# A change to a kernel

A Trainium2 kernel in raw Bass. Each change is traced through the code before it is run; then its result is given, and at the end why.

## The inputs

From the reference program:

~~~python
D_MODEL = 1024
BATCH = 1
SEQ = 512
DEPTH = 1
DEC_BATCH = 8
DEC_SEQ = 4
PAST_LEN = 256
PAGE_SIZE = 128
D_RNN = D_MODEL
RNN_BLOCKS = 16
RNN_BLOCK_W = D_RNN // RNN_BLOCKS
CONV_W = 4
LRU_C = 8.0
N_HEADS = 8
HEAD_DIM = 64
ATT_W = N_HEADS * HEAD_DIM
IDX_HEADS = 8
IDX_DIM = 64
TOPK_MAX = 256
QBLOCK = 128
N_BUCKETS = 32
MAX_DISTANCE = 128
D_FF = ((-(-8 * D_MODEL // 3) + 255) // 256) * 256
P_DIM = 256
EPS = 1e-6
IN_WIDTHS = (D_RNN, D_RNN, ATT_W, ATT_W, ATT_W, IDX_HEADS * IDX_DIM, IDX_DIM, IDX_HEADS, D_MODEL, D_MODEL)
D_IN = sum(IN_WIDTHS)
kernel_name = 'hybrid_rglru_dsa_decoder_step'
~~~

The reference program's inputs, by name, type and shape:

~~~text
x_prompt: float32 [1, 512, 1024]
x_sample: float32 [8, 4, 1024]
p_prompt: float32 [1, 1, 512, 256]
p_sample: float32 [1, 8, 4, 256]
cache_k: float32 [1, 20, 128, 8, 64]
cache_v: float32 [1, 20, 128, 8, 64]
cache_idx_k: float32 [1, 20, 128, 64]
state_rglru_h: float32 [1, 8, 1024]
state_conv: float32 [1, 8, 3, 1024]
page_table: int32 [8, 2]
rel_bias: float32 [32, 8]
norm_mix: float32 [1, 1024]
w_in: float32 [1, 1024, 6216]
conv_w: float32 [1, 4, 1024]
conv_b: float32 [1, 1024]
w_rg_a: float32 [1, 16, 64, 64]
b_rg_a: float32 [1, 1024]
w_rg_x: float32 [1, 16, 64, 64]
b_rg_x: float32 [1, 1024]
lru_lambda: float32 [1, 1024]
w_rnn_out: float32 [1, 1024, 1024]
w_att_out: float32 [1, 512, 1024]
w_o: float32 [1, 1024, 1024]
norm_ffn: float32 [1, 1024]
w_ffn_gate: float32 [1, 1024, 2816]
w_ffn_up: float32 [1, 1024, 2816]
w_ffn_down: float32 [1, 2816, 1024]
norm_ple: float32 [1, 1024]
w_ple_gate: float32 [1, 1024, 1024]
w_ple_proj: float32 [1, 256, 1024]
norm_final: float32 [1024]
~~~

## The kernel

This version passes the check below. Parts that the changes do not touch are left out, as marked.

~~~python
from contextlib import ExitStack
import numpy as np
import concourse.bass as bass
from concourse import mybir
F32 = mybir.dt.float32
F32R = mybir.dt.float32r
I32 = mybir.dt.int32
ALU = mybir.AluOpType
ACT = mybir.ActivationFunctionType
P = 128
D = 1024
DC = D // P
SEQ = 512
NB = 8
NJ = 4
NS = NB * NJ
T = SEQ + NS
HT = T // 2
TT = SEQ // P
NH = 8
HD = 64
ATT = NH * HD
HP = NH // 2
PG = 128
NPG = 2
PAST = NPG * PG
SK = PAST + NS
DFF = 2816
FC = DFF // P
PD = 256
EPS = 1e-6
TOPK_P = SEQ // 4
TOPK_S = (PAST + NJ) // 4
# ... lines 34 to 36 left out
MASKED = -3.0e38
TAKEN = -3.4e38
TAKEN_BELOW = -3.3e38
PAD = -3.2e38
OFF = -1.0e30
RING = 4
UC = 8
CW = 4
EXT = CW - 1 + SEQ + NB * (CW - 1 + NJ)
EO = EXT - (CW - 1)
EH = EO // 2
S0 = SEQ + CW - 1
ST = CW - 1 + NJ
FA = 12
FFN_HALVES = ((0, FA), (FA, FC - FA))
R_MIX, R_FFN, R_PLE, R_FIN, R_CW, R_CB, R_BA, R_BX, R_LAM, R_SC, R_SH = 0, 1, 2, 3, 4, 8, 9, 10, 11, 12, 36
NR = 44
C_CP, C_CS, C_HP, C_HS, NC = 0, 3, 27, 28, 36
W_AT = dict(xr=0, gr=D, q=2 * D, k=2 * D + ATT, v=2 * D + 2 * ATT, iq=2 * D + 3 * ATT,
            ik=2 * D + 4 * ATT, ga=2 * D + 4 * ATT + HD + NH, gb=3 * D + 4 * ATT + HD + NH)
def plan_tiles():
    def w_in(kind, j, cols=P):
        return (kind, j, [("w_in", 0, DC, W_AT[kind] + P * j, cols, "h", 0)])
    def square(kind, j, weight, operand, chunks=DC):
        return (kind, j, [(weight, 0, chunks, P * j, P, operand, 0)])
    tiles = [w_in("iq", j) for j in range(HP)] + [w_in("ik", 0, HD + NH)]
    for kind in ("q", "k", "v"):
        tiles += [w_in(kind, j) for j in range(HP)]
    tiles.append(w_in("xr", 0))
    for c in range(DC):
        tiles += [w_in("xr", c + 1)] * (c + 1 < DC) + [w_in("gr", c)]
    for j in range(DC):
        tiles += [w_in("ga", j), square("rnn", j, "w_rnn_out", "y")]
# ... lines 70 to 76 stand in the diff
        half = fn // 2
# ... lines 78 to 83 stand in the diff
UNITS = [(t, k, u) for t, (_, _, us) in enumerate(TILES) for k, u in enumerate(us)]
FIRST = {}
for _n, (_t, _k, _u) in enumerate(UNITS):
    FIRST.setdefault(TILES[_t][:2] if TILES[_t][0] != "down" else ("down", TILES[_t][1], UNITS[_n][2][1] >= FA), _n)
FIRST_TILE = {}
for _t, (_k, _j, _u) in enumerate(TILES):
    FIRST_TILE.setdefault(_k, _t)
NTH = {}
# ... lines 92 to 127 left out
def hybrid_decoder_step(nc, a, o):
# ... lines 129 to 131 left out
    def place(name, shape, dt=F32, over=None, plus=0):
        size = 4 * int(np.prod(shape[1:]))
        if over is None:
            spot[name] = free[0]
            free[0] += (size + 31) // 32 * 32
        else:
            spot[name] = spot[over] + plus
        assert spot[name] + size <= 229344, (name, spot[name] + size - 229344)
        return nc.alloc_sbuf_tensor_at(name, shape, dt, offset=spot[name])
# ... lines 141 to 154 left out
    score = [None] + [place(f"score{i}", [P, P * (i + 1)]) for i in range(1, TT)]
    score_s = place("score_s", [NS, SK + 8])
# ... lines 157 to 159 left out
    prmT = place("prmT", [P, DC, NR])
# ... lines 161 to 165 left out
    top8 = place("top8", [P, 8])
# ... lines 167 to 177 left out
    relb = place("relb", [NBUCK, NH], F32, "act_lo", 24064)
# ... lines 179 to 182 left out
    rs_s = place("rs_s", [P, 2, SK], F32, "act_hi", 4096)
    sel = place("sel", [NS, 2, P], F32, "act_hi", 6400)
    selT = place("selT", [P, 2, NS], F32, "act_hi", 7424)
# ... lines 186 to 192 stand in the diff
    pts = place("pts", [P, NPG, 2, P], F32, "act_lo", 12032)
    ptn = place("ptn", [NS, 2, P], F32, "act_lo", 14080)
    ps_s = place("ps_s", [P, 2, SK], F32, "act_lo", 15104)
    qbd = place("qbd", [P, NB, HP, NS], F32, "act_hi", 13312)
    bias_s = place("bias_s", [P, SK], F32, "ikw")
    bias_n = place("bias_n", [P, NJ], F32, "ikw", 1152)
    bd = place("bd", [P, DC, 2, P], F32, "iqT")
    line = 4 * (EXT + 5)
    xe = [place(f"xe{i}", [P, EXT], F32, "x", line * i) for i in range(2)]
    xc = [place(f"xc{i}", [P, EO], F32, "x", line * (2 + i)) for i in range(2)]
# ... lines 203 to 205 left out
    stO = place("stO", [P, DC, NC], F32, "x", line * 7)
# ... lines 207 to 217 left out
    pp = place("pp", [P, DC, T], F32, "qT")
    sqacc = place("sqacc", [P, T], F32, "iqT")
    sqt = [place(f"sqt{i}", [P, T], F32, "iqT", 2176 * (1 + i)) for i in range(2)]
    rb = place("rb", [P, T], F32, "iqT", 2176 * 3)
# ... lines 222 to 225 left out
    x_d = nc.dram_tensor("x_saved", [P, DC * T], F32, kind="Internal").ap()
    ctx = ExitStack()
    with ctx:
        def sem(name):
            return ctx.enter_context(nc.semaphore(name))
        def sems(name, n):
            return [sem(f"{name}{i}") for i in range(n)]
        w_loaded = sems("w_loaded", RING)
        w_hi, w_lo, w_used = sem("w_hi"), sem("w_lo"), sem("w_used")
        tile_read = sems("tile_read", 2)
        aux_done, aux_read = sem("aux_done"), sems("aux_read", 2)
        x_in, prm_in, page_in, idxp_in = sems("x_in", TT + 1), sem("prm_in"), sem("page_in"), sem("idxp_in")
        small_in, bd_in, bias_in = sem("small_in"), sem("bd_in"), sem("bias_in")
        kpg_in, th_in, p_in, x_back = sems("kpg_in", 2), sems("th_in", 2), sem("p_in"), sem("x_back")
        ik_dup, lines_saved, x_saved = sem("ik_dup"), sem("lines_saved"), sem("x_kept")
        out_done, ktok_out = sem("out_done"), sems("ktok_out", 2)
        ident_ok, ones_ok, pool_const = sem("ident_ok"), sem("ones_ok"), sem("pool_const")
        dve_step, pool_step, act_step = sem("dve_step"), sem("pool_step"), sem("act_step")
        sq_done, rstd_v, rstd_a, diag_ok = sem("sq_done"), sem("rstd_v"), sem("rstd_a"), sem("diag_ok")
        n_t, n_hi, n_lo_v, n_lo_p = sem("n_t"), sem("n_hi"), sem("n_lo_v"), sem("n_lo_p")
# ... lines 246 to 252 stand in the diff
        xc_ok, q_lru, sqrt_ok, u_ok, hs_ok = sem("xc_ok"), sem("q_lru"), sem("sqrt_ok"), sem("u_ok"), sem("hs_ok")
        yt_ok, y_hi, y_lo = sem("yt_ok"), sem("y_hi"), sem("y_lo")
        tm_ok, exp_ok, p_ok, tr_done = sem("tm_ok"), sem("exp_ok"), sem("p_ok"), sem("tr_done")
        pT_ok, pv_done, o_hi, o_lo = sem("pT_ok"), sem("pv_done"), sem("o_hi"), sem("o_lo")
        m_t, m_hi, m_lo, p_hi_ok = sem("m_t"), sem("m_hi"), sem("m_lo"), sem("p_hi_ok")
        f_hi, f_lo, xf_ok, fs_v, fs_a = sem("f_hi"), sem("f_lo"), sem("xf_ok"), sem("fs_v"), sem("fs_a")
        def tiles_of(kind):
            return [t for t, (k, _, _) in enumerate(TILES) if k == kind]
        def acc(t):
            s = 2 * (t % 2)
            return psD[:, s:s + 2, 0:HT]
        def two(ap):
            return ap.rearrange("p (a b) -> p a b", a=2)
        def seqs(ap):
            return ap.rearrange("p (b c) -> p b c", c=ST)
        def bank(job):
            return psX[AUX[job] % 2]
        def got_tile(eng, t):
            eng.wait_ge(w_used, LAST_UNIT[t] + 1)
# ... lines 272 to 275 left out
        def read_tile(ins, t):
            return ins.then_inc(tile_read[t % 2], 1)
        def job_read(eng, job):
            n = AUX[job]
            eng.wait_ge(aux_read[n % 2], n // 2 + 1)
        def tile_is_read(eng, kind, j, last=False):
# ... lines 282 to 286 left out
        def x_is_new(eng, k, c):
            if k == 0:
                tile_is_read(eng, "wo", c)
            elif k == 1:
                tile_is_read(eng, "down", c, True)
# ... lines 292 to 297 stand in the diff
        def _(sp):
            def load(n):
                if n >= len(UNITS):
                    return
                _, _, (w, r0, rc, c0, cc, _, _) = UNITS[n]
                if n >= RING:
                    sp.wait_ge(w_lo, n - RING + 1)
                src = a[w][0, P * r0:P * (r0 + rc), c0:c0 + cc].rearrange("(c p) n -> p c n", p=P)
                sp.dma_start(wraw[:, n % RING, 0:rc, 0:cc], src).then_inc(w_loaded[n % RING], 16)
# ... lines 307 to 318 left out
            sp.dma_start(prm[R_CW:R_CW + CW, :], a["conv_w"][0]).then_inc(prm_in, 16)
# ... lines 320 to 331 left out
                    for r in range(2):
                        sp.dma_start(idxp[:, NPG * b + g, r, :], src).then_inc(idxp_in, 16)
# ... lines 334 to 345 stand in the diff
            job_read(sp, "ik")
            sp.dma_start(o["idx_k_prompt"][0, 0].rearrange("(t p) d -> p t d", p=P),
# ... lines 348 to 350 left out
            for n in range(9, 13):
                load(n)
            sp.wait_ge(lines_saved, 16)
            sp.wait_ge(ik_dup, 16)
            for g in range(NB // 2):
                for jj in range(NJ):
# ... lines 357 to 359 left out
                    sp.dma_start(rows, lines_d[:, 0, LMAX - jj:LMAX - jj + NJ]).then_inc(bias_in, 16)
# ... lines 361 to 400 left out
            for h in range(NH):
# ... lines 402 to 409 left out
                if h == 1:
                    job_read(sp, "st_a")
                    job_read(sp, "st_b")
                    sp.dma_start(o["conv_prompt"][0, 0], orow[C_CP:C_CS, :]).then_inc(out_done, 16)
                    sp.dma_start(o["conv_sample"][0].rearrange("b i d -> (b i) d"), orow[C_CS:C_HP, :])\
                        .then_inc(out_done, 16)
                    sp.dma_start(o["h_prompt"][0], orow[C_HP:C_HS, :]).then_inc(out_done, 16)
# ... lines 417 to 441 left out
            sp.wait_ge(x_saved, 16)
        @block.scalar
        def _(act):
            sc = nc.scalar
            steps = [0]
            def link(ins):
                steps[0] += 1
                ins.then_inc(act_step, 1)
                act.wait_ge(act_step, steps[0])
            def round_weights(n):
                if n >= len(UNITS):
                    return
                _, _, (_, _, rc, _, cc, _, _) = UNITS[n]
                act.wait_ge(w_loaded[n % RING], 16 * (n // RING + 1))
                if n >= RING:
                    act.wait_ge(w_used, n - RING + 1)
                sc.copy(whi[:, n % RING, 0:rc, 0:cc], wraw[:, n % RING, 0:rc, 0:cc]).then_inc(w_hi, 1)
            def norm_hi(k, c):
                act.wait_ge(n_t, DC * k + c + 1)
                if k and c == 0:
                    act.wait_ge(w_used, h_last[k])
                sc.copy(h_hi[:, c, :], nbuf[c % 4][:]).then_inc(n_hi, 1)
            def root(dst, src, signal):
                sc.activation(dst, src, ACT.Sqrt).then_inc(signal, 1)
# ... lines 466 to 492 left out
            for c in range(2, DC):
                if c % 2:
                    round_weights(c // 2)
                norm_hi(0, c)
            job_read(act, "prm")
            link(sc.activation(lru[:, 0, :], prmT[:, :, R_LAM], ACT.Abs))
            sc.activation(lru[:, 1, :], lru[:, 0, :], ACT.Exp, scale=-1.0).then_inc(lru_a, 1)
            n = 0
            for t in tiles_of("iq"):
                got_tile(act, t)
                act.wait_ge(diag_ok, 2)
# ... lines 504 to 510 stand in the diff
                        read_job(sc.copy(dst, bank(("iks", k))), ("iks", k))
            t = tiles_of("ik")[0]
            got_tile(act, t)
            link(sc.copy(two(ikw[0:HD + NH, :]), acc(t)[0:HD + NH]))
            read_tile(sc.copy(two(ik2[0:HD, :]), acc(t)[0:HD]), t)
            round_weights(n + RING)
            n += 1
            def index_relu(s):
                got_job(act, ("idx", s))
                if s >= 2:
                    act.wait_ge(idx_acc, s - 1)
# ... lines 522 to 533 left out
            def value_rows(t):
                rows = P if t < TT else NS
                got_job(act, ("vout", t))
                dst = vtok[:, t, :] if t < TT else vtok_s[:]
                read_job(sc.copy(dst, bank(("vout", t))[0:rows, :]), ("vout", t))
            def past_keys(b):
                for g in range(NPG):
                    got_job(act, ("kts", b, g))
                    if b >= 2 and g == 0:
                        act.wait_ge(slogit_b, b - 1)
                    dst = kts[b % 2][:, :, PG * g:PG * (g + 1)]
                    src = bank(("kts", b, g))[:].rearrange("p (m s) -> p m s", s=PG)
                    read_job(sc.copy(dst, src), ("kts", b, g))
            for kind, dst, scale in (("q", qT, HD ** -0.5), ("k", kT, 1.0), ("v", vT, 1.0)):
                for t in tiles_of(kind):
# ... lines 549 to 552 left out
                    if kind == "v":
                        if j == 0:
                            act.wait_ge(x_saved, 16)
# ... lines 556 to 558 left out
                        elif j == 2:
                            key_rows(TT)
                            past_keys(0)
                        else:
                            past_keys(2)
                    got_tile(act, t)
                    read_tile(sc.activation(two(dst[:, j, :]), acc(t), ACT.Copy, scale=scale), t)
                    round_weights(n + RING)
                    n += 1
                    if kind == "v" and j <= 1:
# ... lines 569 to 582 stand in the diff
                              accum_out=sstat[:, 2 + g:3 + g]).then_inc(sexp_ok, 1)
            def sample_turned():
                got_job(act, "spt")
                read_job(sc.copy(pts[:].rearrange("p a g q -> p (a g q)"), bank("spt")), "spt")
                got_job(act, "spn")
                read_job(sc.copy(ptn[:].rearrange("p g q -> p (g q)"), bank("spn")[0:NS, 0:2 * P]), "spn")
            def sample_out_hi():
                act.wait_ge(spv_b, NB)
                for h in range(2):
                    src = psX[2][HD * h:HD * (h + 1), 0:HP * 64].rearrange("p (m b h j) -> p m b h j", m=HP, b=NB, h=2)
                    for m in range(HP):
                        sc.copy(act_hi[HD * h:HD * (h + 1), 8 + m, SEQ:T].rearrange("p (b j) -> p b j", j=NJ),
                                src[:, m, :, h, :]).then_inc(so_hi, 1)
            def conv_line(c, t):
                s = c % 2
# ... lines 598 to 604 stand in the diff
                sc.copy(seqs(xe[s][:, S0:EXT])[:, :, 0:CW - 1],
                        prmT[:, c, R_SC:R_SH].rearrange("p (b i) -> p b i", b=NB)).then_inc(xe_ok, 1)
                sc.copy(xe[s][:, CW - 1:CW - 1 + HT], ps[:, 0, :]).then_inc(xe_ok, 1)
                sc.copy(xe[s][:, CW - 1 + HT:S0], ps[:, 1, 0:SEQ - HT]).then_inc(xe_ok, 1)
                read_tile(sc.copy(seqs(xe[s][:, S0:EXT])[:, :, CW - 1:ST],
# ... lines 610 to 615 stand in the diff
                              bias=prmT[:, c, R_CB:R_CB + 1]).then_inc(tap0, 1)
# ... lines 617 to 622 stand in the diff
                        got_job(act, job)
                        read_job(sc.activation(dst[:, EH * k:EH * (k + 1)], bank(job)[:, 0:EH], ACT.Tanh, scale=0.5,
                                               bias=lru[:, 4 + g, c:c + 1]), job)
                    if g == 0:
                        job_read(act, ("gate", c, 0, 0))
                        job_read(act, ("gate", c, 0, 1))
                        sc.activation(rq[:], rq[:], ACT.Tanh, scale=lru[:, 3, c:c + 1],
                                      bias=lru[:, 3, c:c + 1]).then_inc(q_lru, 1)
            def gelu_path(c, t):
# ... lines 632 to 636 left out
                read_tile(sc.activation(two(gel[c % 2][:]), acc(t), ACT.Gelu_apprx_tanh), t)
            def lru_root(c):
                act.wait_ge(q_lru, c + 1)
                if c >= 1:
                    act.wait_ge(hs_ok, c)
                root(sq[:], rq[:], sqrt_ok)
# ... lines 643 to 652 stand in the diff
                gates(c)
                if c == 0:
                    sample_turned()
                lru_root(c)
                if c + 1 < DC:
                    conv_line(c + 1, NTH[("xr", c + 1, False)])
                    round_weights(n + RING)
# ... lines 660 to 682 left out
            def attend_out_hi(m):
                act.wait_ge(pv_done, 2 * TT * (m + 1))
                sc.copy(act_hi[:, 8 + m, 0:SEQ], psX[3][:]).then_inc(o_hi, 1)
# ... lines 686 to 735 left out
            def square(k, c):
                x_is_new(act, k, c)
                i = DC * k + c
                if i >= 2:
                    act.wait_ge(sqacc_ok, i - 1)
                sc.activation(sqt[i % 2][:], x[:, c, :], ACT.Square).then_inc(sq_ok, 1)
            for j in range(DC):
# ... lines 743 to 760 stand in the diff
                t0 = FIRST_TILE["gate"] + half * (2 * FA + DC)
                for f in range(fn):
                    t = t0 + 2 * f
                    got_tile(act, t)
                    if k >= 2:
                        tile_is_read(act, "up", k - 2)
                    read_tile(sc.activation(two(sg[k % 2][:]), acc(t), ACT.Silu), t)
                    round_weights(n + RING)
# ... lines 769 to 776 left out
                for j in range(DC):
                    round_weights(n + RING)
                    round_weights(n + 1 + RING)
# ... lines 780 to 787 stand in the diff
                t = FIRST_TILE["pg"] + j
                got_tile(act, t)
                if j >= 2:
                    act.wait_ge(xn_ok, j - 1)
                read_tile(sc.activation(two(sg[j % 2][:]), acc(t), ACT.Tanh, scale=0.5), t)
                round_weights(n + RING)
                n += 1
                if j >= 1:
                    square(2, j - 1)
                    sc.activation(pp[:, j - 1, :], x[:, j - 1, :], ACT.Copy,
                                  scale=prmT[:, j - 1, R_FIN:R_FIN + 1]).then_inc(xf_ok, 1)
            square(2, DC - 1)
            sc.activation(pp[:, DC - 1, :], x[:, DC - 1, :], ACT.Copy,
                          scale=prmT[:, DC - 1, R_FIN:R_FIN + 1]).then_inc(xf_ok, 1)
# ... lines 802 to 811 left out
        def _(dve):
            v = nc.vector
            steps = [0]
            def link(ins):
                steps[0] += 1
                ins.then_inc(dve_step, 1)
                dve.wait_ge(dve_step, steps[0])
# ... lines 819 to 821 left out
            def norm_scale(k, c, gain, factor):
# ... lines 823 to 825 left out
                v.scalar_tensor_tensor(nbuf[c % 4][:], x[:, c, :], prmT[:, c, gain:gain + 1], factor,
                                       ALU.mult, ALU.mult).then_inc(n_t, 1)
            def norm_lo(k, c):
                dve.wait_ge(n_hi, DC * k + c + 1)
                v.tensor_tensor(h_lo[:, c, :], nbuf[c % 4][:], h_hi[:, c, :].bitcast(F32), ALU.subtract)\
                    .then_inc(n_lo_v, 1)
# ... lines 832 to 871 left out
            link(v.tensor_tensor(z, z, e, ALU.mult))
            link(v.tensor_tensor(z2, z, z, ALU.mult))
            link(v.tensor_scalar(s, z2, 1.0 / 17, None, ALU.mult))
            for k in range(15, 1, -2):
                link(v.scalar_tensor_tensor(s, s, 1.0 / k, z2, ALU.add, ALU.mult))
            link(v.scalar_tensor_tensor(s, s, 1.0, z, ALU.add, ALU.mult))
            link(v.tensor_scalar(z, prmT[:, :, R_LAM], -1.0, 0.0, ALU.mult, ALU.max))
            link(v.scalar_tensor_tensor(s, s, 2.0, z, ALU.mult, ALU.add))
# ... lines 880 to 885 stand in the diff
            link(v.tensor_copy(iktok[:, 0:TT, :], src[:, 0:TT, :]))
            read_job(v.tensor_copy(iktok[0:NS, TT, :], src[0:NS, TT, :]), "ik")
            job_read(dve, "ik")
            link(v.tensor_scalar(iwtok[:, 0:TT, :], iktok[:, 0:TT, HD:kw], NH ** -0.5, None, ALU.mult))
# ... lines 890 to 895 stand in the diff
                job_read(dve, ("idx", st))
                r, wt = relu[st % 2][:, 0:w], iwtok[:, i, h:h + 1]
                if h == 0:
                    ins = v.tensor_scalar(score[i][:], r, wt, None, ALU.mult)
                else:
# ... lines 901 to 906 stand in the diff
                src = bank("iwcol")[:, NH * g:NH * (g + 1)].unsqueeze(1).broadcast_to([P, NB // 2, NH])
                ins = v.tensor_tensor(iwsc[:], hm[:], src, ALU.mult)
# ... lines 909 to 911 left out
                else:
                    link(ins)
# ... lines 914 to 919 stand in the diff
                    .then_inc(rs_ok, 1)
# ... lines 921 to 941 stand in the diff
            link(v.tensor_copy(bias_s[:, PAST:SK].rearrange("p (b j) -> p b j", j=NJ), new))
            for g in range(2):
                ins = v.tensor_tensor(ps_s[:, g, :], psX[2 + g][:, 0:SK], bias_s[:], ALU.add)
                link(ins)
            for g in range(2):
                job = ("smask", g)
                got_job(dve, job)
                read_job(v.tensor_tensor_reduce(ps_s[:, g, :], ps_s[:, g, :], bank(job)[:, 0:SK], -1.0, 3.0e38,
# ... lines 950 to 956 left out
            def sample_out_lo():
                dve.wait_ge(so_hi, 2 * HP)
                for h in range(2):
                    rows = slice(HD * h, HD * (h + 1))
                    src = psX[2][rows, 0:HP * 64].rearrange("p (m b h j) -> p m b h j", m=HP, b=NB, h=2)
                    for m in range(HP):
                        def line(t):
# ... lines 964 to 978 stand in the diff
                if c:
                    dve.wait_ge(yt_ok, c)
                link(v.tensor_scalar(hs[:], rq[:], 1.0, None, ALU.add))
                link(v.reciprocal(hs[:], hs[:]))
                dve.wait_ge(sqrt_ok, c + 1)
                link(v.tensor_tensor(sq[:], sq[:], hs[:], ALU.mult))
                v.tensor_scalar(rq[:], hs[:], 2.0, -1.0, ALU.mult, ALU.add)
                job_read(dve, ("gate", c, 1, 0))
                job_read(dve, ("gate", c, 1, 1))
                link(v.scalar_tensor_tensor(ig[:], ig[:], 1.0, xc[s][:], ALU.add, ALU.mult))
                link(v.tensor_tensor(ig[:], ig[:], sq[:], ALU.mult))
                link(v.memset(seqs(rq[:, SEQ:EO])[:, :, 0:CW - 1], 0.0))
                link(v.memset(seqs(ig[:, SEQ:EO])[:, :, 0:CW - 2], 0.0))
                ins = v.tensor_copy(seqs(ig[:, SEQ:EO])[:, :, CW - 2:CW - 1],
                                    prmT[:, c, R_SH:NR].rearrange("p (b i) -> p b i", i=1))
                ins.then_inc(u_ok, 1)
                dve.wait_ge(u_ok, c + 1)
                v.tensor_tensor_scan(hs[:], rq[:], ig[:], 0.0, ALU.mult, ALU.add).then_inc(hs_ok, 1)
# ... lines 997 to 999 left out
            def branch(c):
# ... lines 1001 to 1004 left out
                    dve.wait_ge(y_lo, c - 1)
                link(v.tensor_tensor(hmul[s][:, 0:SEQ], hs[:, 0:SEQ], gel[s][:, 0:SEQ], ALU.mult))
# ... lines 1007 to 1013 stand in the diff
                if c + 1 < DC:
                    conv_taps(c + 1)
# ... lines 1016 to 1022 left out
            def logits(st):
# ... lines 1024 to 1026 left out
                dve.wait_ge(tm_ok, st + 1)
                if st >= 3:
                    dve.wait_ge(tr_done, st - 2)
# ... lines 1030 to 1032 left out
            def normal(st):
                w = P * (st % TT + 1)
                dve.wait_ge(exp_ok, st + 1)
                link(v.reciprocal(stat[:, 28 + st % 2:29 + st % 2], stat[:, 26 + st % 2:27 + st % 2]))
                v.tensor_scalar(pr[st % 3][:, 0:w], pr[st % 3][:, 0:w], stat[:, 28 + st % 2:29 + st % 2], None,
                                ALU.mult).then_inc(p_ok, 1)
# ... lines 1039 to 1049 left out
            for i in range(2 * DC):
                attend(2 * i)
                if i % 2:
# ... lines 1053 to 1056 left out
                    if j == 0:
                        dve.wait_ge(x_saved, 16)
# ... lines 1059 to 1068 left out
            def merged_lower(k):
                dve.wait_ge(m_hi, k + 1)
                v.scalar_tensor_tensor(act_lo[:, k, :], hmul[k % 2][:], 0.5, act_hi[:, k, :].bitcast(F32),
                                       ALU.mult, ALU.subtract).then_inc(m_lo, 1)
            for j in range(DC):
# ... lines 1074 to 1085 left out
                v.tensor_tensor(hmul[j % 2][:], hmul[j % 2][:], x[:, j, :], ALU.add).then_inc(m_t, 1)
                if j >= 1:
                    merged_lower(j - 1)
                if j >= 1 and j - 1 <= TT:
                    tt = j - 1
                    c0, c1 = (P * tt, P * (tt + 1)) if tt < TT else (SEQ, T)
                    dve.wait_ge(p_hi_ok, tt + 1)
# ... lines 1093 to 1096 left out
            def add_square(k, c):
# ... lines 1098 to 1101 left out
                else:
                    dve.wait_ge(sqacc_ok, i)
                    ins = v.tensor_tensor(sqacc[:], sqacc[:], sqt[i % 2][:], ALU.add)
                ins.then_inc(sqacc_ok, 1)
            def row_factor(jobs):
                for k, job in enumerate(jobs):
                    got_job(dve, job)
# ... lines 1109 to 1115 stand in the diff
                got_tile(dve, t)
                read_tile(v.tensor_tensor(two(x[:, j, :]), two(x[:, j, :]), acc(t), ALU.add), t)
                if j >= 1:
# ... lines 1119 to 1125 stand in the diff
                t0 = FIRST_TILE["gate"] + half * (2 * FA + DC)
                for f in range(fn):
                    t = t0 + 2 * f + 1
                    tile_is_read(dve, "gate", k)
                    got_tile(dve, t)
# ... lines 1131 to 1140 left out
                for j in range(DC):
                    t = t0 + 2 * fn + j
                    got_tile(dve, t)
                    read_tile(v.tensor_tensor(two(x[:, j, :]), two(x[:, j, :]), acc(t), ALU.add), t)
                    if half and j >= 1:
# ... lines 1146 to 1152 stand in the diff
                got_tile(dve, t)
                tile_is_read(dve, "pg", j)
                tile_is_read(dve, "pp", j)
# ... lines 1156 to 1181 left out
        def _(pool):
            g_ = nc.gpsimd
            steps = [0]
            def link(ins):
                steps[0] += 1
                ins.then_inc(pool_step, 1)
                pool.wait_ge(pool_step, steps[0])
# ... lines 1189 to 1196 left out
            def norm_lo(k, c):
                pool.wait_ge(n_hi, DC * k + c + 1)
                g_.tensor_tensor(h_lo[:, c, :], nbuf[c % 4][:], h_hi[:, c, :].bitcast(F32), ALU.subtract)\
                    .then_inc(n_lo_p, 1)
# ... lines 1201 to 1209 left out
            def causal(ap, fill):
                return g_.affine_select(out=ap, in_=ap, compare_op=ALU.is_ge, fill=fill, base=0,
                                        pattern=[[-1, P]], channel_multiplier=1)
# ... lines 1213 to 1239 left out
            g_.affine_select(out=hm[:], in_=hm[:], compare_op=ALU.is_ge, fill=0.0, base=NJ - 1,
                             pattern=[[NS, NB // 2], [NJ, NH]], channel_multiplier=-1).then_inc(pool_const, 1)
            for n in range(len(UNITS)):
                if n == U["q"] + 1:
                    all_read(pool, "iq", HP)
                    pool.wait_ge(n_t, DC)
                    link(g_.memset(iqbd[:], 0.0))
                    for h in range(2):
                        rows = slice(HD * h, HD * (h + 1))
                        dst = iqbd[rows].rearrange("p b (m h j) -> p b m h j", h=2, j=NJ)[:, :, :, h, :]
                        src = iqT[rows, :, SEQ:T].rearrange("p m (b j) -> p b m j", j=NJ)
# ... lines 1251 to 1268 stand in the diff
                        h, i = s // TT, s % TT
                        w = P * (i + 1)
                        if i == 0:
                            pool.wait_ge(th_in[h % 2], 16 * (h // 2 + 1))
                        if s == 0:
                            pool.wait_ge(mask_ok, TT)
                        if s >= 2:
                            job_read(pool, ("qk", s - 2))
                        m = mask0 if i == 0 else score[i]
                        g_.tensor_tensor(tm[s % 2][:, 0:w], th[h % 2][:, SEQ - w:SEQ], m[:], ALU.add).then_inc(tm_ok, 1)
                if TILES[UNITS[n][0]][0] == "gr" and TILES[UNITS[n][0]][1] >= 1:
# ... lines 1280 to 1288 stand in the diff
                    pool.wait_ge(masked_in, TT)
                if n == U["q"] + HP + 1:
                    all_read(pool, "q", HP)
# ... lines 1292 to 1294 left out
                    for h in range(2):
                        rows = slice(HD * h, HD * (h + 1))
                        for m in range(HP):
                            c0 = NJ * (2 * m + h)
                            g_.tensor_copy(qbd[rows, :, m, c0:c0 + NJ],
                                           qT[rows, m, SEQ:T].rearrange("p (b j) -> p b j", j=NJ)).then_inc(qbd_ok, 1)
                        pool.wait_ge(qbd_ok, HP * (h + 1))
# ... lines 1302 to 1313 stand in the diff
                        norm_lo(2, c)
        @block.tensor
        def _(pe):
# ... lines 1317 to 1329 left out
            def wait_operand(n, c):
# ... lines 1331 to 1340 left out
                elif n == U["gb"] + 1:
                    pe.wait_ge(o_lo, c + 1)
                    pe.wait_ge(so_lo, 2 * HP)
# ... lines 1344 to 1352 left out
            def run(n, first=True, last=True):
                t, part, (_, _, rc, _, cc, operand, k0) = UNITS[n]
                parts = len(TILES[t][2])
                s = n % RING
                if first:
                    if part == 0 and t >= 2:
                        pe.wait_ge(tile_read[t % 2], t // 2)
                    pe.wait_ge(w_lo, n + 1)
                b0 = 2 * (t % 2)
                if operand == "o":
                    hi, lo = act_hi[:, 8:FA, :], act_lo[:, 8:FA, :]
                else:
                    hi, lo = operands[operand][0][:], operands[operand][1][:]
                for c in range(0 if first else rc // 2, rc if last else rc // 2):
                    wait_operand(n, k0 + c)
                    for w, m in ((whi, hi), (whi, lo), (wlo, hi)):
                        for half in range(2):
                            ins = te.matmul(psD[0:cc, b0 + half, 0:HT], w[:, s, c, 0:cc],
                                            m[:, k0 + c, HT * half:HT * (half + 1)],
                                            start=(part == 0 and c == 0 and w is whi and m is hi),
                                            stop=(part == parts - 1 and c == rc - 1 and w is wlo))
                if last:
                    ins.then_inc(w_used, 1)
# ... lines 1376 to 1406 left out
            b = start_job("rstd_b")
            end_job(te.matmul(b[:, 0:NS], ones[0:NS, :], diag[0:NS, TT, 0:NS], start=True, stop=True))
# ... lines 1409 to 1415 stand in the diff
                for k in range(4):
                    ins = turn(b[:, P * k:P * (k + 1)], idxp[:, 4 * n + k].rearrange("p r d -> p (r d)"))
# ... lines 1418 to 1420 left out
            for k, job in enumerate(("lines_a", "lines_b")):
                b = start_job(job)
                end_job(te.matmul(b[0:NH, 0:w], relb[:], onehot[:, w * k:w * (k + 1)], start=True, stop=True))
            b = start_job("selT")
            pe.wait_ge(pool_const, 2)
# ... lines 1426 to 1433 stand in the diff
            kw = HD + NH
            for t in range(TT + 1):
                c0, c1 = (P * t, P * (t + 1)) if t < TT else (SEQ, T)
# ... lines 1437 to 1457 left out
            pe.wait_ge(iqbd_ok, 2 * HP)
# ... lines 1459 to 1489 left out
            def past_logits(q):
                if q == 0:
                    pe.wait_ge(qbd_ok, 2 * HP)
# ... lines 1493 to 1530 left out
            def gate_sums(c, g):
                for k in range(2):
                    b = start_job(("gate", c, g, k))
                    if g == 0 and k == 0:
                        pe.wait_ge(xc_ok, c + 1)
# ... lines 1536 to 1550 left out
            pe.wait_ge(mask_ok, 1)
# ... lines 1552 to 1588 left out
            def attend_turn(s):
                i = s % TT
                pe.wait_ge(p_ok, s + 1)
                if s == 0:
                    pe.wait_ge(so_lo, 2 * HP)
# ... lines 1594 to 1642 left out
            def sum_squares(k, jobs):
                pe.wait_ge(sqacc_ok, DC * (k + 1))
# ... lines 1645 to 1656 stand in the diff
            pe.wait_ge(sqacc_ok, 3 * DC)
            for t in range(TT + 1):
# ... lines 1659 to 1683 left out
    arrays, ins, outs = {}, {}, {}
# ... lines 1685 to 1688 left out
        ins[name] = nc.dram_tensor(f"in_{name}", array.shape, _mybir.dt.from_np(array.dtype),
                                   kind="ExternalInput").ap()
# ... lines 1691 to 1695 left out
~~~

## The check

Each version is built for the chip and then run in the instruction-level simulator with its race detector on. The run must end, and the outputs must be finite and agree with the reference within bounds. A version can fail by a data race, a semaphore race, a deadlock, NaN or inf, wrong values, a read of memory that it has not written, or a refusal by the build. The simulator fills memory that was never written with NaN and refuses most reads of bytes that still belong to an earlier tile. The race detector takes semaphore waits and drains, with what follows from them, as order. Queue order serves between TensorE's matmuls and transposes, except in the row-tile case below; on another engine it does not order a compute instruction's write after an earlier compute instruction's read, whatever the distance. It also counts as data races, when nothing orders them, two engines on one PSUM bank and 32-partition quadrant, reads included; two matmuls from different row tiles of one tiling mode into one bank and quadrant; and two Pool instructions in which different Q7 cores both read or both write the same 16 partitions, the cores being counted from each operand's start partition. A wait on an engine's compute instruction covers its earlier compute instructions. Most reads of SBUF or PSUM bytes last written under another tensor's name are refused, padding included.

## Change 1, to the kernel above

~~~diff
--- before.py
+++ after.py
@@ -70,7 +70,8 @@
     for j in range(DC):
         tiles += [w_in("gb", j), square("att", j, "w_att_out", "o", HP)]
     tiles += [square("wo", j, "w_o", "m") for j in range(DC)]
-    tiles += [square("pp", j, "w_ple_proj", "p", PD // P) for j in range(DC)]
+    pp = [square("pp", j, "w_ple_proj", "p", PD // P) for j in range(DC)]
+    tiles += pp[0:DC // 2]
     for f0, fn in FFN_HALVES:
         for f in range(f0, f0 + fn):
             tiles += [square("gate", f, "w_ffn_gate", "h"), square("up", f, "w_ffn_up", "h")]
@@ -78,6 +79,7 @@
         for j in range(DC):
             tiles.append(("down", j, [("w_ffn_down", f0 + half * k, half, P * j, P, "f", half * k)
                                       for k in range(2)]))
+    tiles += pp[DC // 2:]
     tiles += [square("pg", j, "w_ple_gate", "h") for j in range(DC)]
     return tiles
 TILES = plan_tiles()
@@ -186,7 +188,7 @@
     hm = place("hm", [P, NB // 2, NH], F32, "act_hi", 7680)
     iwsc = place("iwsc", [P, NB // 2, NH], F32, "act_hi", 7808)
     iktok = place("iktok", [P, TT + 1, HD + NH], F32, "act_hi", 7936)
-    vT = place("vT", [P, HP, T], F32, "x")
+    vT = place("vT", [P, HP, T], F32, "x", 4 * T * (DC - HP))
     ktok = [place(f"ktok{i}", [P, ATT], F32, "act_lo", 2048 * i) for i in range(2)]
     kpg = [place(f"kpg{i}", [P, NPG, ATT], F32, "act_hi", 17408 + 4096 * i) for i in range(2)]
     kts = [place(f"kts{i}", [P, HP, PAST], F32, "act_lo", 17920 + 4096 * i) for i in range(2)]
@@ -246,7 +248,7 @@
         xn_ok, sq_ok, sqacc_ok, rb_v, rb_a = sem("xn_ok"), sem("sq_ok"), sem("sqacc_ok"), sem("rb_v"), sem("rb_a")
         idx_acc, iqbd_ok, iwcol_ok, sdots = sem("idx_acc"), sem("iqbd_ok"), sem("iwcol_ok"), sem("sdots")
         rs_ok, ss_copied, masked_in = sem("rs_ok"), sem("ss_copied"), sem("masked_in")
-        topk_ok, mask_ok = sem("topk_ok"), sem("mask_ok")
+        topk_ok, topk_s_ok, mask_ok = sem("topk_ok"), sem("topk_s_ok"), sem("mask_ok")
         qbd_ok, slogit_b, sexp_ok, sp_ok = sem("qbd_ok"), sem("slogit_b"), sem("sexp_ok"), sem("sp_ok")
         spv_b, so_hi, so_lo = sem("spv_b"), sem("so_hi"), sem("so_lo")
         lru_a, lru_v, bd_zero, xe_ok, tap0 = sem("lru_a"), sem("lru_v"), sem("bd_zero"), sem("xe_ok"), sem("tap0")
@@ -292,6 +294,7 @@
             else:
                 eng.wait_ge(xn_ok, c + 1)
         U = {k: FIRST[(k, 0)] for k in ("iq", "ik", "q", "k", "v", "xr", "ga", "gb", "wo", "pp", "pg")}
+        U["pp2"] = FIRST[("pp", DC // 2)]
         h_last = (0, U["wo"], FIRST[("down", 0, True)])
         block = ctx.enter_context(nc.Block())
         @block.sync
@@ -334,12 +337,11 @@
             job_read(sp, ("x", DC - 2))
             job_read(sp, ("x", DC - 1))
             sp.dma_start(x_d, x[:].rearrange("p c t -> p (c t)")).then_inc(x_saved, 16)
-            load(RING)
+            for n in range(RING, 8):
+                load(n)
             job_read(sp, "lines_a")
             job_read(sp, "lines_b")
             sp.dma_start(lines_d, lines[:].unsqueeze(1).broadcast_to([NH, P, LW])).then_inc(lines_saved, 16)
-            for n in range(RING + 1, 8):
-                load(n)
             tile_is_read(sp, "ik", 0)
             sp.dma_start(ik2[HD:P, :], ikw[0:HD, :]).then_inc(ik_dup, 16)
             load(8)
@@ -504,7 +506,7 @@
                 read_tile(sc.copy(two(iqT[:, t, :]), acc(t)), t)
                 round_weights(n + RING)
                 n += 1
-                if n == 1:
+                if n == U["ik"]:
                     for k in range(4):
                         got_job(act, ("iks", k))
                         dst = iks[:, 2 * k:2 * k + 2, :].rearrange("p b s -> p (b s)")
@@ -569,14 +571,6 @@
                         key_rows(2 * j + 1)
                     elif kind == "v":
                         past_keys(2 * j - 3)
-            past_keys(4)
-            past_keys(5)
-            past_keys(6)
-            value_rows(0)
-            value_rows(1)
-            past_keys(7)
-            for tt in range(2, TT + 1):
-                value_rows(tt)
             def sample_exp(g):
                 job_read(act, ("smask", g))
                 sc.activation(ps_s[:, g, :], ps_s[:, g, :], ACT.Exp, bias=sstat[:, g:g + 1], scale=-1.0,
@@ -598,7 +592,6 @@
                 if c >= 2:
                     act.wait_ge(xc_ok, c - 1)
                 else:
-                    job_read(act, ("vout", TT))
                     act.wait_ge(bd_zero, 2)
                 got_tile(act, t)
                 ps = acc(t)
@@ -610,6 +603,8 @@
                                   ps[:, 1, SEQ - HT:HT].rearrange("p (b j) -> p b j", j=NJ)), t)
                 act.wait_ge(xe_ok, 3 * (c + 1))
                 tile_is_read(act, "xr", c)
+                if c == 1:
+                    job_read(act, ("vout", TT))
                 if c >= 2:
                     act.wait_ge(u_ok, c - 1)
                 sc.activation(xc[s][:], xe[s][:, 0:EO], ACT.Identity, scale=prmT[:, c, R_CW:R_CW + 1],
@@ -617,6 +612,8 @@
             def gates(c):
                 if c >= 1:
                     act.wait_ge(hs_ok, c)
+                else:
+                    act.wait_ge(lru_v, 1)
                 for g, dst in ((0, rq), (1, ig)):
                     for k in range(2):
                         job = ("gate", c, g, k)
@@ -643,10 +640,17 @@
             def y_upper(c):
                 act.wait_ge(yt_ok, c + 1)
                 sc.copy(act_hi[:, c, :], hmul[c % 2][:]).then_inc(y_hi, 1)
-            act.wait_ge(lru_v, 1)
+            past_keys(4)
             conv_line(0, NTH[("xr", 0, False)])
             round_weights(n + RING)
             n += 1
+            past_keys(5)
+            past_keys(6)
+            value_rows(0)
+            value_rows(1)
+            past_keys(7)
+            for tt in range(2, TT + 1):
+                value_rows(tt)
             sample_exp(0)
             sample_exp(1)
             for c in range(DC):
@@ -743,18 +747,22 @@
                 round_weights(n + RING)
                 n += 1
                 square(0, j)
+            def projection(j0):
+                nonlocal n
+                for j in range(j0, j0 + DC // 2):
+                    t = NTH[("pp", j, False)]
+                    got_tile(act, t)
+                    read_tile(sc.copy(two(pp[:, j, :]), acc(t)), t)
+                    round_weights(n + RING)
+                    n += 1
+            def row_root(k):
+                for half in range(2):
+                    act.wait_ge(rb_v, 2 * k + half + 1)
+                    part = rb[:, HT * half:HT * (half + 1)]
+                    root(part, part, rb_a)
+            projection(0)
+            row_root(0)
             for j in range(DC):
-                t = FIRST_TILE["pp"] + j
-                if j == 4:
-                    act.wait_ge(rb_v, 1)
-                    root(rb[:], rb[:], rb_a)
-                if j >= 4:
-                    norm_hi(1, j - 4)
-                got_tile(act, t)
-                read_tile(sc.copy(two(pp[:, j, :]), acc(t)), t)
-                round_weights(n + RING)
-                n += 1
-            for j in range(4, DC):
                 norm_hi(1, j)
             k = 0
             for half, (f0, fn) in enumerate(FFN_HALVES):
@@ -780,8 +788,8 @@
                     n += 2
                     if half:
                         square(1, j)
-            act.wait_ge(rb_v, 2)
-            root(rb[:], rb[:], rb_a)
+            projection(DC // 2)
+            row_root(1)
             for j in range(DC):
                 norm_hi(2, j)
             for j in range(DC):
@@ -880,6 +888,15 @@
             v.tensor_scalar(sp_, s, 2.0, None, ALU.mult)
             v.tensor_scalar(lru[:, 4, :], prmT[:, :, R_BA], 0.5, None, ALU.mult)
             v.tensor_scalar(lru[:, 5, :], prmT[:, :, R_BX], 0.5, None, ALU.mult).then_inc(lru_v, 1)
+            def conv_taps(c):
+                s = c % 2
+                dve.wait_ge(tap0, c + 1)
+                for j in range(1, CW):
+                    link(v.scalar_tensor_tensor(xc[s][:], xe[s][:, j:j + EO], prmT[:, c, R_CW + j:R_CW + j + 1],
+                                                xc[s][:], ALU.mult, ALU.add))
+                v.tensor_copy(stO[:, c, C_CP:C_CS], xe[s][:, SEQ:S0])
+                v.tensor_copy(stO[:, c, C_CS:C_HP].rearrange("p (b i) -> p b i", b=NB),
+                              seqs(xe[s][:, S0:EXT])[:, :, NJ:ST]).then_inc(xc_ok, 1)
             got_job(dve, "ik")
             kw = HD + NH
             src = bank("ik")[:, 0:(TT + 1) * kw].rearrange("p (t c) -> p t c", c=kw)
@@ -890,6 +907,22 @@
             v.tensor_scalar(iwtok[0:NS, TT, :], iktok[0:NS, TT, HD:kw], NH ** -0.5, None, ALU.mult)\
                 .then_inc(iwcol_ok, 1)
             dve.wait_ge(iwcol_ok, 1)
+            def to_mask(work):
+                return v.tensor_scalar(work, work, TAKEN_BELOW, OFF, ALU.is_gt, ALU.mult)
+            def top_round(work, keys, k, rows, r):
+                link(v.max(top8[0:rows, :], work[:, 0:keys]))
+                left = k - 8 * r
+                if left < 8:
+                    link(v.memset(top8[0:rows, left:8], PAD))
+                link(v.match_replace(work[:], top8[0:rows, :], work[:], TAKEN))
+            def top_rounds(i, first, last):
+                if first == 0:
+                    dve.wait_ge(masked_in, i)
+                for r in range(first, last):
+                    top_round(score[i], P * (i + 1), TOPK_P, P, r)
+                if last == TOPK_P // 8:
+                    to_mask(score[i][:]).then_inc(topk_ok, 1)
+            done = 0
             for st in range(NH * (TT - 1)):
                 i, h = 1 + st // NH, st % NH
                 w = P * (i + 1)
@@ -901,6 +934,11 @@
                     dve.wait_ge(idx_acc, st)
                     ins = v.scalar_tensor_tensor(score[i][:], r, wt, score[i][:], ALU.mult, ALU.add)
                 ins.then_inc(idx_acc, 1)
+                if st >= 12:
+                    more = 5 if st == 17 else 1
+                    top_rounds(1, done, done + more)
+                    done += more
+            assert done == TOPK_P // 8
             got_job(dve, "iwcol")
             dve.wait_ge(pool_const, 2)
             for g in range(2):
@@ -914,6 +952,7 @@
                 link(v.tensor_reduce(stat[:, 60 + g:61 + g], iwsc[:].rearrange("p b h -> p (b h)"),
                                      mybir.AxisListType.X, ALU.add))
             link(v.tensor_scalar(stat[:, 60:62], stat[:, 60:62], HD ** -0.5, None, ALU.mult))
+            top_rounds(2, 0, 4)
             dve.wait_ge(sdots, 1)
             for g in range(2):
                 v.tensor_scalar(rs_s[:, g, :], psX[2 + g][:, 0:SK], 0.0, stat[:, 60 + g:61 + g], ALU.max, ALU.mult)\
@@ -921,21 +960,13 @@
             v.memset(score_s[:, SK:SK + 8], PAD).then_inc(ss_copied, 1)
             got_job(dve, "sidx")
             read_job(v.tensor_copy(score_s[:, 0:SK], bank("sidx")[0:NS, 0:SK]), "sidx")
-            def top_k(work, keys, k, rows):
-                for r in range(-(-k // 8)):
-                    link(v.max(top8[0:rows, :], work[:, 0:keys]))
-                    left = k - 8 * r
-                    if left < 8:
-                        link(v.memset(top8[0:rows, left:8], PAD))
-                    link(v.match_replace(work[:], top8[0:rows, :], work[:], TAKEN))
-            def to_mask(work):
-                return v.tensor_scalar(work, work, TAKEN_BELOW, OFF, ALU.is_gt, ALU.mult)
             dve.wait_ge(masked_in, TT)
-            top_k(score_s, SK, TOPK_S, NS)
-            to_mask(score_s[:, 0:SK]).then_inc(topk_ok, 1)
-            for i in range(1, TT):
-                top_k(score[i], P * (i + 1), TOPK_P, P)
-                to_mask(score[i][:]).then_inc(topk_ok, 1)
+            for r in range(-(-TOPK_S // 8)):
+                top_round(score_s, SK, TOPK_S, NS, r)
+            to_mask(score_s[:, 0:SK]).then_inc(topk_s_ok, 1)
+            top_rounds(2, 4, TOPK_P // 8)
+            top_rounds(3, 0, TOPK_P // 8)
+            conv_taps(0)
             dve.wait_ge(slogit_b, NB)
             dve.wait_ge(bias_in, 16 * 2 * NB // 2 * NJ)
             new = bias_n[:].unsqueeze(1).broadcast_to([P, NB, NJ])
@@ -964,15 +995,6 @@
                             return t[rows, 8 + m, SEQ:T].rearrange("p (b j) -> p b j", j=NJ)
                         v.tensor_tensor(line(act_lo), src[:, m, :, h, :], line(act_hi).bitcast(F32), ALU.subtract)\
                             .then_inc(so_lo, 1)
-            def conv_taps(c):
-                s = c % 2
-                dve.wait_ge(tap0, c + 1)
-                for j in range(1, CW):
-                    link(v.scalar_tensor_tensor(xc[s][:], xe[s][:, j:j + EO], prmT[:, c, R_CW + j:R_CW + j + 1],
-                                                xc[s][:], ALU.mult, ALU.add))
-                v.tensor_copy(stO[:, c, C_CP:C_CS], xe[s][:, SEQ:S0])
-                v.tensor_copy(stO[:, c, C_CS:C_HP].rearrange("p (b i) -> p b i", b=NB),
-                              seqs(xe[s][:, S0:EXT])[:, :, NJ:ST]).then_inc(xc_ok, 1)
             def recurrence(c):
                 s = c % 2
                 dve.wait_ge(q_lru, c + 1)
@@ -1007,7 +1029,6 @@
                 v.tensor_tensor(hmul[s][:, SEQ:T].rearrange("p (b j) -> p b j", j=NJ),
                                 seqs(hs[:, SEQ:EO])[:, :, CW - 1:ST],
                                 gel[s][:, SEQ:T].rearrange("p (b j) -> p b j", j=NJ), ALU.mult).then_inc(yt_ok, 1)
-            conv_taps(0)
             sample_normal()
             for c in range(DC):
                 recurrence(c)
@@ -1109,7 +1130,7 @@
                     half = rb[:, HT * k:HT * (k + 1)]
                     read_job(v.tensor_scalar(half, bank(job)[:, 0:HT], 1.0 / D, EPS, ALU.mult, ALU.add), job)
                     job_read(dve, job)
-                v.reciprocal(rb[:], rb[:]).then_inc(rb_v, 1)
+                    v.reciprocal(half, half).then_inc(rb_v, 1)
             dve.wait_ge(x_back, 16)
             for j in range(DC):
                 t = FIRST_TILE["wo"] + j
@@ -1119,7 +1140,7 @@
                     add_square(0, j - 1)
             add_square(0, DC - 1)
             row_factor(("ss1a", "ss1b"))
-            dve.wait_ge(rb_a, 1)
+            dve.wait_ge(rb_a, 2)
             norm(1, R_FFN, rb[:])
             k = 0
             for half, (f0, fn) in enumerate(FFN_HALVES):
@@ -1146,7 +1167,7 @@
                         add_square(1, j - 1)
             add_square(1, DC - 1)
             row_factor(("ss2a", "ss2b"))
-            dve.wait_ge(rb_a, 2)
+            dve.wait_ge(rb_a, 4)
             norm(2, R_PLE, rb[:])
             for j in range(DC):
                 t = FIRST_TILE["pg"] + j
@@ -1251,18 +1272,20 @@
                         for m in range(HP):
                             g_.tensor_copy(dst[:, :, m, :], src[:, :, m, :]).then_inc(iqbd_ok, 1)
                         pool.wait_ge(iqbd_ok, HP * (h + 1))
-                if n == U["xr"]:
-                    job_read(pool, ("vout", TT))
+                if n - U["q"] in range(2, 2 + TT - 1):
+                    i = n - U["q"] - 1
+                    pool.wait_ge(idx_acc, NH * i)
+                    causal(score[i][:, P * i:P * (i + 1)], MASKED).then_inc(masked_in, 1)
+                if n == U["xr"] - 1:
+                    pool.wait_ge(x_saved, 16)
                     for s in range(2):
                         ins = g_.memset(xe[s][:, 0:CW - 1], 0.0)
                         if s:
                             ins.then_inc(bd_zero, 1)
                         else:
                             link(ins)
-                if n == FIRST[("gate", 0)] - 2:
-                    norm_lo(1, 1)
                 if n == FIRST[("gate", 0)]:
-                    for c in range(3, DC, 2):
+                    for c in range(1, DC, 2):
                         norm_lo(1, c)
                 if U["ga"] <= n < U["gb"]:
                     for s in (2 * (n - U["ga"]), 2 * (n - U["ga"]) + 1):
@@ -1280,9 +1303,6 @@
                     y_lower(TILES[UNITS[n][0]][1] - 1)
                 lower_weights(n + RING)
                 if n == U["q"] + HP:
-                    for i in range(1, TT):
-                        pool.wait_ge(idx_acc, NH * i)
-                        causal(score[i][:, P * i:P * (i + 1)], MASKED).then_inc(masked_in, 1)
                     pool.wait_ge(ss_copied, 1)
                     job_read(pool, "sidx")
                     own_new_keys(score_s[:, PAST:SK], MASKED).then_inc(masked_in, 1)
@@ -1302,12 +1322,12 @@
                     job_read(pool, ("idx", NH * (TT - 1) - 1))
                     g_.memset(bd[:], 0.0).then_inc(bd_zero, 1)
                 if n == U["k"] + HP - 1:
-                    pool.wait_ge(topk_ok, 1)
+                    pool.wait_ge(topk_s_ok, 1)
                     own_new_keys(score_s[:, PAST:SK], OFF).then_inc(mask_ok, 1)
                     pool.wait_ge(mask_ok, 1)
                 if n == U["ga"] - 3:
                     for i in range(1, TT):
-                        pool.wait_ge(topk_ok, 1 + i)
+                        pool.wait_ge(topk_ok, i)
                         causal(score[i][:, P * i:P * (i + 1)], OFF).then_inc(mask_ok, 1)
                 if n == U["pg"] - 1:
                     for c in range(1, DC, 2):
@@ -1409,7 +1429,8 @@
             for c in range(2, DC):
                 x_chunk(c)
             run(0)
-            run(1)
+            for n in range(1, U["ik"]):
+                run(n)
             pe.wait_ge(idxp_in, 16 * 2 * NB * NPG)
             for n in range(4):
                 b = start_job(("iks", n))
@@ -1426,8 +1447,7 @@
             for g in range(2):
                 ins = turn(b[:, NS * g:NS * (g + 1)], sel[:, g, :])
             end_job(ins)
-            for n in range(2, U["q"]):
-                run(n)
+            run(U["ik"])
             run(U["q"], last=False)
             b = start_job("ik")
             tile_is_read(pe, "ik", 0)
@@ -1645,12 +1665,14 @@
                 for half, job in enumerate(jobs):
                     b = start_job(job)
                     end_job(te.matmul(b[:, 0:HT], ones[:], sqacc[:, HT * half:HT * (half + 1)], start=True, stop=True))
-            for n in range(U["wo"], U["pp"]):
+            for n in range(U["wo"], U["pp"] + 2):
                 run(n)
             sum_squares(0, ("ss1a", "ss1b"))
-            for n in range(U["pp"], U["pg"]):
+            for n in range(U["pp"] + 2, U["pp2"] + 2):
                 run(n)
             sum_squares(1, ("ss2a", "ss2b"))
+            for n in range(U["pp2"] + 2, U["pg"]):
+                run(n)
             for n in range(U["pg"], len(UNITS)):
                 run(n)
             b = start_job("ss3")
~~~

### Trace

1. Hunks in order.
- Tiles: `pp` tiles 0..3 stay before the FFN, 4..7 move after the last `down`; `U["pp2"]` is new.
- `vT` moves to `x` plus `4*T*(DC-HP)`.
- New semaphore `topk_s_ok`.
- SP: `load(4..7)` now precede the `lines` waits.
- ACT: the `iks` copies come after the fourth `iq` tile.
- ACT: `past_keys(5..7)` and `value_rows` move after `conv_line(0)`; the `vout` wait moves to `c == 1`, before the `xc` write; the `lru_v` wait moves into `gates(0)`.
- ACT: `projection`, and `row_root` with two `rb_a` increments per norm.
- DVE: top-k rounds interleaved, `conv_taps(0)` earlier, reciprocal per half, `rb_a` waits 2 and 4.
- Pool: `causal(MASKED)` spread over units; `xe` memset at `U["xr"]-1` behind `x_saved`; `norm_lo(1,1)` merged; `topk` waits renumbered.
- PE: `run` ranges and `sum_squares` positions.

2. Units: iq 0..3, ik 4, q 5..8, k 9..12, v 13..16, xr0 17, xr1 18, gr0 19. `U["ik"]`=4, `U["q"]`=5, `U["xr"]`=17.

3. Bytes over `x`. `vT` starts at 4*544*4 = 8704 and ends at 17408, the size of `x`. `line` = 4*(571+5) = 2304. `xe0` 0..2284, `xe1` 2304..4588, `xc0` 4608..6880, `xc1` 6912..9184, `stO` 16128..17280. So `xc1` overlaps `vT` head pair 0 (8704..10880), and `stO` overlaps head pair 3 (15232..17408).

4. Is `xc1` written while `vT` is read? `conv_line(1)` has `job_read(act, ("vout", TT))` directly before the `xc[1]` activation, and ACT itself performed that read earlier. Closed. `conv_line(0)` touches bytes below 6880 only; `x_saved` was awaited on ACT at v tile 0 and on Pool before the memset.

5. Is `stO[:, 0]` written while `vT` is read? `conv_taps(0)` writes `stO[:, 0, 0:27]`, bytes 16128..16236. In `vT` head pair 3 these are elements (16128-15232)/4 = 224 to 250, tokens of token tile 1. The only wait there on another engine is `dve.wait_ge(tap0, 1)`. ACT increments `tap0` in `conv_line(0)`, after `got_tile(act, t)` for xr0. Before the change, `conv_line(0)` also held `job_read(act, ("vout", TT))`, which ordered every `vT` read before `tap0`; that line is removed for c = 0. What remains is the PE position of the `vout` jobs against `run(17)`.

6. PE order around units 13..19 lies in lines 1459 to 1588, mostly left out and unchanged. ACT now does `past_keys(4)`, `conv_line(0)`, `past_keys(5)`, `past_keys(6)`, `value_rows(0)`, `value_rows(1)`, `past_keys(7)`, `value_rows(2..4)`. Aux jobs alternate over two banks (`psX[AUX[job] % 2]`), so PE can run at most two jobs ahead of ACT's reads. Two cases follow. If `run(17)` came after `kts 6` or later jobs, PE would need ACT to read `kts 5`, while ACT waits in `conv_line(0)` for tile 17: deadlock. If `run(17)` comes at most two jobs after `kts 4`, the `vout` jobs come after it, and `tap0` reaching 1 says nothing about them. In the passing code the order past_keys 4, 5, 6, value_rows 0, 1 matched PE's job order, and the insertion point after `past_keys(4)` fits the second case. Either way `tap0` does not cover `vout 1`.

7. Other DVE waits before `conv_taps(0)` include `masked_in`, `idx_acc`, `sdots`, jobs `iwcol`, `sidx`. `idx_acc` is DVE's own count; the others listed come from Pool units up to 9 and PE work before the v tiles are consumed. `slogit_b >= NB`, which would follow `kts 7` and so `vout 1` in PE order, is awaited only after `conv_taps(0)`. The write of `stO[:, 0]` and PE's read of `vT[:, 3, 128:256]` in `vout 1` therefore have no wait between them. The lines of the `vout` job are left out, but `value_rows` copies a bank of 512 columns per token tile, which requires all four head pairs. If DVE wins, the read meets bytes under the name `stO`; DVE first runs 28 more top-k rounds of linked instructions, so PE more likely reads first and the unordered write is a race.

8. Early section, deadlock? PE runs 0..3, then `iks`, `lines`, `selT`, run 4. ACT reads tile 0, then `round_weights(4)` needs `load(4)`, which needs `w_lo` >= 1; `load(7)` needs `w_lo` >= 4, from the prologue. Moving the loads ahead of `job_read(sp, "lines_a")` removes the cycle: ACT reaches `round_weights(7)` and then `iks` without `lines`. The reader of `lines` is left out.

9. `masked_in`: n = 7, 8, 9 give i = 1, 2, 3, waiting on `idx_acc` 8, 16, 24; `own_new_keys` at n = 9 is the fourth. DVE at st = 12 waits `masked_in >= 1`, needing Pool at n = 7 and `idx_acc` 8, already passed. Pool reaching n = 7 needs `lower_weights(10)`, hence `w_used` near 7 and `load(10)` behind `job_read(sp, "ik")`; the PE interleave of `idx` jobs with runs 5..6 is left out. Rounds: st 12..23 give 11 + 5 = 16, so the assert holds. `top_rounds(2,0,4)` waits 2. `masked_in >= 4` (`TT`) covers score_s and score 3. `idx_acc >= st` still counts correctly, since rounds do not increment it.

10. `top8` reuse: each `max` follows a linked `match_replace`. `to_mask(score[1])` is unlinked and next touched by Pool after `topk_ok >= 1`; counts 1, 2, 3 match i. `topk_s_ok` has one increment, one wait.

11. `bd_zero >= 2`: increments at the `bd` memset and at n = 16, both on Pool in order. Pool at 16 needs units up to 15 used; fine.

12. `rb`: `rb_v` 1,2 then 3,4; `row_root(k)` waits 2k+1, 2k+2; DVE waits 2 and 4. Each reciprocal follows `job_read(dve, job)`. The halves are disjoint. The final norm is left out; it uses `fs_v`, `fs_a` by name.

13. Tile parity: four tiles moved keeps parity even. PE runs pp0, pp1 before `sum_squares(0)`; pp0 needs `tile_read` of wo6, done by DVE without `ss1`. ACT `projection(0)` precedes `row_root(0)`, and `round_weights` of gate units needs, besides `w_loaded`, only `w_used` of pp units. Pool's `norm_lo(1,·)` at gate 0 follows the lowering of units through gate0+3 minus one. `t0 = FIRST_TILE["gate"] + ...` is unaffected. `h_last[1]` = `U["wo"]` unchanged. The second projection needs the `p` operand to survive the FFN; its placement is left out.

14. Weighing. The semaphore counts close. The write of `stO[:, 0]` over `vT` head pair 3 in the earlier `conv_taps(0)` lost its printed order against the `vout` reads. A deadlock would come first if `run(17)` sits late on PE, which is less likely. The forecast is a data race on bytes 16128..16236 of the `x` region.

Verdict before the run: it fails with a data race (chance of passing: 25 in 100).

### Result

The version failed with a data race.

~~~text
RaceCondition: Single-core race (core 0)
READ(vT_102) without proper synchronization with prior op WRITE(stO_123) which is DVE instruction #205, but this READ is only synchronized with DVE instructions through #143.
Prior Instruction I-3261 : DVE TensorCopy wait:S[dve_step]>=140 out=[dt.float32@stO_123_set:[[288, 128], [1, 3]]] in=[dt.float32@xe0_116_set+512:[[571, 128], [1, 3]]] 
Current Instruction I-6214 :  PE Matmult out=[dt.float32@psX0_set+384:[[512, 128], [1, 128]]] in=[dt.float32@ident_68_set:[[128, 128], [1, 128]], dt.float32@vT_102_set+1760:[[2176, 128], [1, 128]]] start_tensor_calc=True stop_tensor_calc=True is_transpose=True tile_size=(128, 128) tile_position=(0, 0)  update:S[aux_done]++1
~~~

## Trying a fix

Step 5 found this fault. The prior WRITE of stO_123, DVE #205, is the copy into `stO[:, 0, 0:3]`; the READ of vT_102 is PE's turn at +1760, head pair 3 from token 128, ordered only through DVE #143. Moving `vT` off `stO` keeps the early `conv_taps(0)`.

~~~diff
--- before.py
+++ after.py
@@ -189,5 +189,5 @@
     iwsc = place("iwsc", [P, NB // 2, NH], F32, "act_hi", 7808)
     iktok = place("iktok", [P, TT + 1, HD + NH], F32, "act_hi", 7936)
-    vT = place("vT", [P, HP, T], F32, "x", 4 * T * (DC - HP))
+    vT = place("vT", [P, HP, T], F32, "x", 12 * (EXT + 5))
     ktok = [place(f"ktok{i}", [P, ATT], F32, "act_lo", 2048 * i) for i in range(2)]
     kpg = [place(f"kpg{i}", [P, NPG, ATT], F32, "act_hi", 17408 + 4096 * i) for i in range(2)]
~~~

`vT` then covers bytes 6912 to 15616 of `x`: behind `xc0`, which ends at 6880, and before `stO` at 16128. The only newly covered part, 6912 to 8704, lies in `xc1`, whose first write already waits for `("vout", TT)`. No semaphore or order changes, so no new deadlock arises. The remaining risk is a fault hidden behind this one, such as the life of the `p` operand through the FFN, whose placement is left out. Chance of passing: 70 in 100.

The patched version passed the check.

The patched version passed the check; it was not run on a chip. The patch cures the fault: `vT` now ends at 15616, below `stO` at 16128, so the early `conv_taps(0)` stays and no wait is added. It gives up no printed overlap. That nothing else live sits in 6912..8704 rests partly on left-out lines. The doubt about the `p` operand raised no failure. No hunk of the change was tested alone.

## Why change 1 failed

The deciding rule is from the Trainium skill, "Trainium Architecture — The Big Picture": engines run in parallel and synchronize only through semaphores. Before the change at least two things protected these reads of `vT`: `vT` ended at byte 8704, clear of `stO`, and `job_read(act, ("vout", TT))` stood before `tap0` for c = 0. A chip would be harmed whenever the copies land first, since conv state replaces values of tokens 224..250 (not run).

The trace in hindsight. The forecast was right. Steps 3, 5 and 7 decided it: the byte ranges recount correctly and name the reported pair. Step 7 guessed "PE more likely reads first"; the message gives the DVE write as the prior access. Its "28 more top-k rounds" leaves out the nine rounds of `score_s`: between the wait for `masked_in` to reach `TT` and `conv_taps(0)` DVE runs 9 + 12 + 16 = 37. Step 13's "through gate0+3 minus one" is false: the preceding trip, n = gate0-1, lowers unit gate0+3. Step 5 omits that the old `vT` (0..8704) never overlapped `stO`. Steps 6, 7, 8, 9, 12 and 13 rested partly on left-out lines. The deadlock doubt of step 6 is settled: the patched version keeps `conv_line(0)` after `past_keys(4)` and ends.

To carry over. When a change shifts an overlaid buffer, moves a writer earlier or drops a wait, recompute the byte ranges of every tensor placed over the same base, small ones included. For each overlap that is new, or whose accesses or waits the change moved, find what orders every read of the old tensor before the first write of the new one on those bytes: between engines, a wait or a chain of waits.
